# A change to a kernel

A Trainium2 kernel in Tile for eight cores. Each change is traced through the code before it is run; then its result is given, and at the end why.

## The inputs

From the reference program:

~~~python
D_MODEL = 2048
BATCH = 1
SEQ = 256
DEPTH = 2
CHUNK = 64
N_MIXERS = 2
N_ATTN_LAYERS = (DEPTH + 1) // 2
N_CONV_LAYERS = DEPTH // 2
HEAD_DIM = 64
N_Q_HEADS = D_MODEL // HEAD_DIM
N_KV_HEADS = 8
GROUPS = N_Q_HEADS // N_KV_HEADS
WINDOW = 128
WINDOW_CHUNKS = WINDOW // CHUNK
ROPE_THETA = 500000.0
ROT_DIM = HEAD_DIM // 4
ROT_HALF = ROT_DIM // 2
CONV_WIDTH = 31
D_FF = 5632
FFN_CONV_WIDTH = 3
LN_EPS = 1e-5
ALPHA = (2.0 * DEPTH) ** 0.25
BETA = (8.0 * DEPTH) ** -0.25
kernel_name = "hybrid_swa_sink_conformer_convffn_deepnorm"
_drawn_inputs = setup_float32
def setup_float32(seed: int = 0) -> dict:
    key = jax.random.key(0)
    ks = jax.random.split(key, 20)
    f32 = jnp.float32
    d, hd = D_MODEL, N_Q_HEADS * HEAD_DIM
    kvd = N_KV_HEADS * HEAD_DIM
    def nrm(k, shape, scale):
        return jax.random.normal(k, shape, f32) * scale
    return {
        "x": jax.random.normal(ks[0], (BATCH, SEQ, d), f32),
        "attn_wq": nrm(ks[1], (N_ATTN_LAYERS, d, hd), d ** -0.5),
        "attn_wk": nrm(ks[2], (N_ATTN_LAYERS, d, kvd), d ** -0.5),
        "attn_wv": nrm(ks[3], (N_ATTN_LAYERS, d, kvd), d ** -0.5 * BETA),
        "attn_wo": nrm(ks[4], (N_ATTN_LAYERS, hd, d), hd ** -0.5 * BETA),
        "attn_sinks": nrm(ks[5], (N_ATTN_LAYERS, N_Q_HEADS), 0.5),
        "conv_w_in": nrm(ks[6], (N_CONV_LAYERS, d, 2 * d), d ** -0.5),
        "conv_dw": nrm(ks[7], (N_CONV_LAYERS, CONV_WIDTH, d), CONV_WIDTH ** -0.5),
        "conv_norm_g": 1.0 + nrm(ks[8], (N_CONV_LAYERS, d), 0.02),
        "conv_norm_b": nrm(ks[9], (N_CONV_LAYERS, d), 0.02),
        "conv_w_out": nrm(ks[10], (N_CONV_LAYERS, d, d), d ** -0.5 * BETA),
        "ffn_w_up": nrm(ks[11], (DEPTH, d, 2 * D_FF), d ** -0.5),
        "ffn_dw": nrm(ks[12], (DEPTH, FFN_CONV_WIDTH, 2 * D_FF), FFN_CONV_WIDTH ** -0.5),
        "ffn_w_down": nrm(ks[13], (DEPTH, D_FF, d), D_FF ** -0.5 * BETA),
        "norm_g": 1.0 + nrm(ks[14], (DEPTH, 2, d), 0.02),
        "norm_b": nrm(ks[15], (DEPTH, 2, d), 0.02),
    }
def setup_float32(seed=0):
    import zlib
    import numpy as np
    out = dict(_drawn_inputs(seed))
    spreads = {}
    factors = {'attn_sinks': 199.414,
     'conv_norm_g': 69.848,
     'conv_norm_b': 67.961,
     'attn_wq': 3.494,
     'attn_wk': 3.481,
     'attn_wv': 2.712,
     'attn_wo': 2.69}
    for name, (base, spread) in spreads.items():
        noise = np.random.default_rng([zlib.crc32(name.encode()), seed]).standard_normal(out[name].shape)
        drawn = base * np.exp(spread * noise) if base else spread * noise
        out[name] = __import__('jax').numpy.asarray(drawn.astype(out[name].dtype))
    for name, factor in factors.items():
        out[name] = (out[name] * factor).astype(out[name].dtype)
    return out
def setup_inputs():
    return {k: jnp.asarray(v).astype(jnp.bfloat16) for k, v in setup_float32(0).items()}
~~~

## The kernel

This version passes the check below.

~~~python
import math
import numpy as np
import concourse.bass as bass
from concourse import mybir
BF = mybir.dt.bfloat16
F32 = mybir.dt.float32
I32 = mybir.dt.int32
ALU = mybir.AluOpType
ACTF = mybir.ActivationFunctionType
AXX = mybir.AxisListType.X
C8 = ("core_a", "core_b", "hbm")
GROUPS = [list(range(8))]
D = 2048
SEQ = 256
H = 128
ALPHA = (2.0 * 2) ** 0.25
EPS = 1e-5
NF = 704
def input_shard_spec():
    return {
        "attn_wq": (None, None, C8),
        "attn_wk": (None, None, C8),
        "attn_wv": (None, None, C8),
        "attn_wo": (None, None, C8),
        "attn_sinks": (None, C8),
        "conv_dw": (None, None, C8),
        "conv_norm_g": (None, C8),
        "conv_norm_b": (None, C8),
        "conv_w_out": (None, None, C8),
        "ffn_w_down": (None, C8, None),
        "norm_g": (None, None, C8),
        "norm_b": (None, None, C8),
    }
def _const_table():
    inv = 500000.0 ** (-np.arange(0, 16, 2, dtype=np.float32) / 16.0)
    ang = np.arange(SEQ, dtype=np.float32)[:, None] * inv[None, :]
    cos, sin = np.cos(ang), np.sin(ang)
    c = np.ones((128, SEQ), np.float32)
    s = np.zeros((128, SEQ), np.float32)
    rot = np.zeros((128, 128), np.float32)
    for base in (0, 64):
        for i in range(8):
            c[base + i] = cos[:, i]
            c[base + 8 + i] = cos[:, i]
            s[base + i] = sin[:, i]
            s[base + 8 + i] = sin[:, i]
            rot[base + 8 + i, base + i] = -1.0
            rot[base + i, base + 8 + i] = 1.0
    ident = np.eye(128, dtype=np.float32)
    return ident, rot, c, s
def kernel(tc, ins, outs):
    import ml_dtypes
    nc = tc.nc
    out = outs[0]
    pid = nc.sync.partition_id()
    ppid = nc.gpsimd.partition_id()
    ident_np, rot_np, c_np, s_np = _const_table()
    cst_d = nc.inline_tensor(
        np.concatenate([ident_np, rot_np], axis=1).astype(ml_dtypes.bfloat16), name="cst_ir"
    )
    cs_d = nc.inline_tensor(np.concatenate([c_np[:, 0:128], s_np[:, 0:128], c_np[:, 128:256], s_np[:, 128:256]], axis=1).astype(np.float32), name="cst_cs")
    pools = [
        tc.sbuf_pool(name="w", bufs=1),
        tc.sbuf_pool(name="act", bufs=1),
        tc.sbuf_pool(name="tmp", bufs=2),
        tc.psum_pool(name="psup", bufs=4),
        tc.psum_pool(name="psd", bufs=2),
        tc.psum_pool(name="psch", bufs=1),
    ]
    wp, ap_, tmp, psup, psd, psch = [p.__enter__() for p in pools]
    sched = tc.manual_schedule()
    sched.__enter__()
    hist = []
    def wload(dst, src):
        i = nc.sync.dma_start(out=dst, in_=src)
        if len(hist) >= 8:
            tc.add_manual_dep(
                i.ins,
                hist[-2].ins.name,
                mybir.DependencyInfo(mybir.DependencyClass.Sync, mybir.DependencyReason.DATA),
                reason="weight stream pacing",
            )
        hist.append(i)
        return i
    cst = ap_.tile([128, 256], BF, name="cst")
    wload(cst[:], cst_d[:, :])
    ident, rotT = cst[:, 0:128], cst[:, 128:256]
    x_d = ins["x"]
    xnat = [ap_.tile([128, D], BF, name=f"big{h}", tag=f"big{h}") for h in range(2)]
    wload(xnat[0][:], x_d[0, 0:128, :])
    wkv = wp.tile([128, 16, 128], BF, name="wkv", tag="cg0")
    wkd = ap_.tile([128, 16, 64], BF, name="wkd", tag="gat0")
    wvd = ap_.tile([128, 16, 64], BF, name="wvd", tag="gat1")
    wload(wkd[:], ins["attn_wk"][0].rearrange("(p k) c -> p k c", p=128))
    wload(wvd[:], ins["attn_wv"][0].rearrange("(p k) c -> p k c", p=128))
    wq = [wp.tile([128, 8, 256], BF, name=f"wq{i}", tag=f"wa{i}") for i in range(2)]
    wq_d = ins["attn_wq"][0].rearrange("(p k) c -> p k c", p=128)
    wload(wq[0][:], wq_d[:, 0:8, :])
    csl = [ap_.tile([128, 2, 128], F32, name=f"cs{h}") for h in range(2)]
    wload(csl[0][:].rearrange("p a s -> p (a s)"), cs_d[:, 0:256])
    wload(wq[1][:], wq_d[:, 8:16, :])
    wload(xnat[1][:], x_d[0, 128:256, :])
    wload(csl[1][:].rearrange("p a s -> p (a s)"), cs_d[:, 256:512])
    wo = [wp.tile([128, 8, 256], BF, name=f"wo{i}", tag=f"wa{2 + i}") for i in range(2)]
    wo_d = ins["attn_wo"][0].rearrange("(k p) c -> p k c", p=128)
    for i in range(2):
        wload(wo[i][:], wo_d[:, i * 8 : i * 8 + 8, :])
    xT = ap_.tile([128, 2, 16, 128], BF, name="xT", tag="diag")
    kT = ap_.tile([128, 320], BF, name="kT")
    vT = ap_.tile([128, 320], BF, name="vT")
    zeros = ap_.tile([128, 256], BF, name="zeros")
    c1875 = ap_.tile([128, 1], F32, name="c1875")
    sgt = [[ap_.tile([128, 9, 4], F32, name=f"sg{n}_{h}") for h in range(2)] for n in range(5)]
    nc.vector.memset(zeros[:], 0.0)
    nc.vector.memset(kT[:, 0:64], 0.0)
    nc.vector.memset(vT[:, 0:64], 0.0)
    nc.vector.memset(c1875[:], 1.875 * D)
    for t in sgt[0] + sgt[1] + sgt[2] + sgt[3] + sgt[4]:
        nc.gpsimd.memset(t[:, 8, :], 0.0)
        nc.gpsimd.memset(t[:, 8, 2:3], D * D * EPS)
    def gbuf(nm, tag):
        return [ap_.tile([128, 16, 128], BF, name=f"{nm}{h}", tag=f"{tag}{h}") for h in range(2)]
    def xbuf(nm):
        return [ap_.tile([128, 16, 130], BF, name=f"{nm}{h}", tag=f"{nm}{h}") for h in range(2)]
    xnb = {0: xbuf("xn0"), 1: xbuf("xn1"), 2: xbuf("xn2")}
    bufs = {}
    blk = {"n": 0, "sent": 0, "total": 0}
    def open_block():
        n = blk["n"]
        if n:
            assert blk["sent"] == blk["total"]
            blk["cm"].__exit__(None, None, None)
        if n == 0:
            bufs["o"] = gbuf("go", "gat")
            outs_ = [t[:] for t in bufs["o"]] + [t[:, 0:8, :] for t in sgt[0]] + [t[:, :, 2:130] for t in xnb[0]]
            total = 6
        elif n == 1:
            bufs["a0"] = gbuf("a0_", "gat")
            bufs["cg"] = [
                (wp if h == 0 else ap_).tile([128, 16, 128], BF, name=f"cg{h}", tag=f"cg{h}") for h in range(2)
            ]
            outs_ = [t[:] for t in bufs["a0"] + bufs["cg"]]
            outs_ += [t[:, 0:8, :] for t in sgt[1] + sgt[2] + sgt[3][0:1]]
            outs_ += [t[:, :, 2:130] for t in xnb[1] + xnb[2][0:1]]
            total = 14
        else:
            bufs["a1"] = gbuf("a1_", "gat")
            bufs["fin"] = [
                t[:].rearrange("p k s -> p (k s)")[:, 0:2048].rearrange("p (r f) -> p r f", r=8) for t in xnb[1]
            ]
            outs_ = [t[:] for t in bufs["a1"]] + [t[a : a + 64] for t in bufs["fin"] for a in (0, 64)] + [xnb[2][1][:, :, 2:130]]
            outs_ += [t[:, 0:8, :] for t in sgt[4] + sgt[3][1:2]]
            total = 12
        cm = tc.collective(replica_groups=GROUPS, shared_outs=outs_, sems=total)
        blk.update(n=n + 1, sent=0, total=total, cm=cm, cc=cm.__enter__())
    def send(dst, src, **pattern):
        cc, i = blk["cc"], blk["sent"]
        inc = cc.remote_dma_broadcast_einops(dst, src, remote_sem=cc.sems[i], **pattern)
        cc.wait_inc(cc.sems[i], inc, acquire=[dst])
        blk["sent"] += 1
        if blk["sent"] == blk["total"] and blk["n"] < 3:
            open_block()
    PF = "R p t s -> S p R t s"
    pq = nc.gpsimd
    sink = ap_.tile([128, 4], BF, name="sink")
    pq.dma_start(out=sink[:], in_=ins["attn_sinks"][0:1, :].broadcast_to([128, 4]))
    xs = []
    for h in range(2):
        t = ap_.tile([128, 256], BF, name=f"xs0_{h}")
        pq.dma_start(out=t[:], in_=x_d[0, h * 128 : (h + 1) * 128, bass.ds(ppid * 256, 256)])
        xs.append(t)
    pr1 = ap_.tile([66, 128], BF, name="pr1")
    pr2 = ap_.tile([82, 128], BF, name="pr2")
    fdw = ins["ffn_dw"]
    V0 = 5632
    pq.dma_start(out=pr2[62:70, :], in_=ins["norm_g"][:, :, :].rearrange("l n (t c) -> (l n) t c", c=128))
    pq.dma_start(out=pr2[70:78, :], in_=ins["norm_b"][:, :, :].rearrange("l n (t c) -> (l n) t c", c=128))
    pq.dma_start(out=pr2[78:80, :], in_=ins["conv_norm_g"][0].rearrange("(t c) -> t c", c=128))
    pq.dma_start(out=pr2[80:82, :], in_=ins["conv_norm_b"][0].rearrange("(t c) -> t c", c=128))
    pq.dma_start(out=pr2[0:62, :], in_=ins["conv_dw"][0].rearrange("j (t c) -> j t c", c=128))
    for l in range(2):
        r = l * 33
        for o, base in ((0, 0), (15, V0)):
            pq.dma_start(
                out=pr1[r + o : r + o + 15, :],
                in_=fdw[l, :, bass.ds(ppid * NF + base, 640)].rearrange("t (j c) -> t j c", c=128),
            )
        for o, base in ((0, 0), (64, V0)):
            pq.dma_start(
                out=pr1[r + 30 : r + 33, o : o + 64], in_=fdw[l, :, bass.ds(ppid * NF + base + 640, 64)]
            )
    gbr = ap_.tile([128, 2, 4, 256], BF, name="gbr")
    for i, nm_ in enumerate(("norm_g", "norm_b")):
        pq.dma_start(
            out=gbr[:, i].rearrange("p a c -> p (a c)"),
            in_=ins[nm_][:, :, :].rearrange("l n c -> (l n c)").unsqueeze(0).broadcast_to([128, 1024]),
        )
    up_w = {0: {}, 1: {}}
    def load_up(l, part):
        wu = ins["ffn_w_up"]
        if part > 0:
            c0, n, kstep = ((0, 256, 8), (256, 384, 4))[part - 1]
            step = kstep if l == 0 else kstep // 2
            for gv, base in ((0, 0), (1, V0)):
                for k in range(0, 16, kstep):
                    t = wp.tile([128, kstep, n], BF, name=f"up{l}_{c0}_{gv}_{k}", tag=f"up_{c0}_{gv}_{k}")
                    for i in range(0, kstep, step):
                        wload(
                            t[:, i : i + step, :],
                            wu[l, (k + i) * 128 : (k + i + step) * 128, bass.ds(pid * NF + base + c0, n)].rearrange(
                                "(k p) c -> p k c", p=128
                            ),
                        )
                    for kk in range(kstep):
                        up_w[l][gv, c0, k + kk] = (t, kk)
            return
        mix = wp.tile([128, 16, 128], BF, name=f"upm{l}", tag="up_mix")
        for o, base in ((0, 0), (64, V0)):
            wload(
                mix[:, :, o : o + 64],
                wu[l, :, bass.ds(pid * NF + base + 640, 64)].rearrange("(k p) c -> p k c", p=128),
            )
        up_w[l]["mix"] = mix
    def load_down(l):
        wd = ins["ffn_w_down"]
        ts = []
        for j in range(6):
            t = wp.tile([128, D], BF, name=f"dn{l}_{j}", tag=f"dn_{j}")
            if j < 5:
                for c in range(0, D, D // (l + 1)):
                    e = c + D // (l + 1)
                    wload(t[:, c:e], wd[l, j * 128 : (j + 1) * 128, c:e])
            else:
                wload(t[64:128, :], wd[l, 640:704, :])
            ts.append(t)
        return ts
    for i in range(3):
        load_up(0, i)
    dn_w = {0: load_down(0)}
    w_in = [[wp.tile([128, 8, 256], BF, name=f"w_in{a}{i}", tag=f"wa{2 * a + i}") for i in range(2)] for a in range(2)]
    for a in range(2):
        for i in range(2):
            wload(
                w_in[a][i][:],
                ins["conv_w_in"][0, i * 1024 : (i + 1) * 1024, bass.ds(pid * 256 + a * D, 256)].rearrange(
                    "(k p) c -> p k c", p=128
                ),
            )
    w_out = [wp.tile([128, 8, 256], BF, name=f"w_out{i}") for i in range(2)]
    wout_d = ins["conv_w_out"][0].rearrange("(k p) c -> p k c", p=128)
    for i in range(2):
        wload(w_out[i][:], wout_d[:, i * 8 : i * 8 + 8, :])
    pc1 = ap_.tile([128, 66], F32, name="pc1")
    pc2 = ap_.tile([128, 82], F32, name="pc2")
    def params():
        for pr, pc, n in ((pr2, pc2, 82), (pr1, pc1, 66)):
            pt = psup.tile([128, 128], BF, name="pt", tag="up")
            nc.tensor.transpose(pt[:, 0:n], pr[:], ident[0:n, 0:n])
            if n == 82:
                nc.vector.tensor_scalar(pc[:, 0:62], pt[:, 0:62], 0.5, None, op0=ALU.mult)
                nc.vector.tensor_copy(pc[:, 62:82], pt[:, 62:82])
            else:
                nc.vector.tensor_copy(pc[:], pt[:, 0:n])
    def g_col(l, n, t):
        return pc2[:, 62 + (l * 2 + n) * 2 + t : 63 + (l * 2 + n) * 2 + t]
    def b_col(l, n, t):
        return pc2[:, 70 + (l * 2 + n) * 2 + t : 71 + (l * 2 + n) * 2 + t]
    RS = math.sqrt(float(D))
    epsc = D * D * EPS
    sinkf = ap_.tile([128, 4], F32, name="sinkf8")
    qT = [ap_.tile([128, 2, 128], BF, name=f"qT{h}") for h in range(2)]
    diag_box = []
    def x_tr(h):
        xv = xnat[h][:].rearrange("p (f k) -> p f k", k=16)
        for i, kk in enumerate(range(0, 16, 4)):
            pt = psup.tile([128, 4, 128], BF, name="pt", tag="up")
            for k in range(4):
                nc.tensor.transpose(pt[:, k, :], xv[:, :, kk + k], ident)
            (nc.vector.tensor_copy if i % 2 == 0 and h == 0 else nc.scalar.copy)(xT[:, h, kk : kk + 4, :], pt[:])
    def warm(n):
        ps = psup.tile([128, 2, 128], F32, name="warm", tag="up")
        for _ in range(n):
            nc.tensor.matmul(ps[:].rearrange("p a s -> p (a s)"), zeros[:, 0:128], zeros[:], start=True, stop=True)
    def qkv_mm(h):
        ps = psup.tile([128, 3, 128], F32, name="qkvps", tag="up")
        for k in range(16):
            nc.tensor.matmul(ps[:, 2, :], wkv[:, k, :], xT[:, h, k, :], start=(k == 0), stop=(k == 15))
        pq_ = [ps, psup.tile([128, 3, 128], F32, name="qkvps2", tag="up")] if h == 0 else [ps, ps]
        if h == 0:
            for i in range(2):
                for m in range(2):
                    for k in range(8):
                        nc.tensor.matmul(
                            pq_[m][:, m, :], wq[i][:, k, m * 128 : (m + 1) * 128], xT[:, h, i * 8 + k, :],
                            start=(i == 0 and k == 0), stop=(i == 1 and k == 7),
                        )
        else:
            for m in range(2):
                for k in range(16):
                    nc.tensor.matmul(
                        ps[:, m, :], wq[k // 8][:, k % 8, m * 128 : (m + 1) * 128], xT[:, h, k, :],
                        start=(k == 0), stop=(k == 15),
                    )
        return pq_
    def qkv_raw(h, pq_):
        raw = tmp.tile([128, 3, 128], BF, name="raw", tag="t1k", bufs=3)
        t1 = tmp.tile([128, 3, 128], F32, name="rope1", tag="t2k", bufs=3)
        ct = csl[h][:, 0, :]
        s0 = 64 + h * 128
        groups = [(slice(0, 3, 2), pq_[0]), (slice(1, 2), pq_[1])] if h == 0 else [(slice(0, 3), pq_[0])]
        for m, p_ in groups:
            n = 3 if h else (2 if m.start == 0 else 1)
            nc.scalar.copy(raw[:, m, :], p_[:, m, :])
            nc.vector.tensor_mul(t1[:, m, :], p_[:, m, :], ct.unsqueeze(1).broadcast_to([128, n, 128]))
        nc.scalar.copy(vT[64:128, s0 : s0 + 128], pq_[0][64:128, 2, :])
        return raw, t1
    def qkv_rope(h, raw, t1):
        s0 = 64 + h * 128
        st = csl[h][:, 1:2, :]
        t2 = tmp.tile([128, 3, 128], F32, name="rope2", tag="t2k", bufs=3)
        rp = psch.tile([128, 3, 128], F32, name="rp", tag=f"ch{h}")
        nc.tensor.matmul(
            rp[:].rearrange("p a s -> p (a s)"), rotT, raw[:].rearrange("p a s -> p (a s)"), start=True, stop=True
        )
        nc.vector.tensor_mul(t2[:], rp[:], st.broadcast_to([128, 3, 128]))
        nc.vector.tensor_add(kT[0:64, s0 : s0 + 128], t1[0:64, 2, :], t2[0:64, 2, :])
        nc.scalar.copy(kT[64:128, s0 : s0 + 128], kT[0:64, s0 : s0 + 128])
        nc.vector.tensor_add(qT[h][:], t1[:, 0:2, :], t2[:, 0:2, :])
    class Done:
        end = None
    free = {"PE": 0, "ACT": 0, "DVE": 0, "POOL": 0}
    clock = {"end": 0}
    threads = []
    def spawn(gen, bonus):
        threads.append({"g": gen, "at": clock["end"], "bonus": bonus, "req": next(gen)})
    def start_of(th):
        eng, dur, lat = th["req"][:3]
        t = max(th["at"] + lat, free[eng.rstrip("*")])
        if len(th["req"]) > 3:
            w = th["req"][3]
            for hd, wl in w() if callable(w) else w:
                if hd.end is None:
                    return None
                t = max(t, hd.end + wl)
        return t
    def run():
        while threads:
            best = None
            for th in threads:
                t = start_of(th)
                if t is None:
                    continue
                key = t - th["bonus"] * (0.1 if th["req"][0] == "PE*" else 1)
                if best is None or key < best[0]:
                    best = (key, t, th)
            _, t, th = best
            eng, dur = th["req"][0].rstrip("*"), th["req"][1]
            free[eng] = clock["end"] = th["at"] = t + dur
            try:
                th["req"] = next(th["g"])
            except StopIteration:
                threads.remove(th)
    uph, dph = [], []
    def slot(lst, n, lat=150):
        return [(lst[-n], lat)] if len(lst) >= n else []
    def attn(h):
        yield "PE", 250, 150
        vw = tmp.tile([128, 2, 64], BF, name=f"vw{h}", bufs=1)
        pv = psch.tile([128, 2, 64], BF, name="pv", tag=f"ch{h}")
        for qc in range(2):
            c = 2 * h + qc
            nc.tensor.transpose(pv[:, qc, :], vT[64:128, 64 * c : 64 * c + 128], ident[64:128, 64:128])
        sc = [psd.tile([128, 2, 128], F32, name=f"sc{e}", tag="dps") for e in range(2)]
        for e in range(2):
            for t in range(2):
                for qc in range(2):
                    c = 2 * h + qc
                    nc.tensor.matmul(
                        sc[e][qc * 64 : (qc + 1) * 64, t, :],
                        qT[h][e * 64 : (e + 1) * 64, t, qc * 64 : (qc + 1) * 64],
                        kT[e * 64 : (e + 1) * 64, 64 * c : 64 * c + 128],
                        start=True,
                        stop=True,
                    )
        nc.scalar.copy(vw[:], pv[:])
        yield "DVE", 1400, 190
        if h == 0:
            for e in range(2):
                nc.vector.memset(sc[e][0:64, :, 0:64], -1e30)
        m = tmp.tile([128, 2, 2], F32, name="m")
        nm = tmp.tile([128, 2, 2], F32, name="nm")
        es = tmp.tile([128, 2, 2], F32, name="es")
        den = tmp.tile([128, 2, 2], F32, name="den")
        sv = sinkf[:].rearrange("p (t e) -> p e t", e=2)
        for e in range(2):
            nc.vector.tensor_reduce(m[:, e, :], sc[e][:], axis=AXX, op=ALU.max)
        nc.vector.tensor_tensor(m[:], m[:], sv, op=ALU.max)
        nc.vector.tensor_scalar(nm[:], m[:], -0.125, None, op0=ALU.mult)
        nc.vector.tensor_sub(es[:], sv, m[:])
        yield "ACT", 1500, 0
        p = tmp.tile([128, 2, 2, 128], F32, name="p", tag="t2k", bufs=3)
        for e in range(2):
            for t in range(2):
                nc.scalar.activation(
                    p[:, e, t, :], sc[e][:, t, :], ACTF.Exp, bias=nm[:, e, t : t + 1], scale=0.125,
                    accum_out=den[:, e, t : t + 1],
                )
        nc.scalar.activation(es[:], es[:], ACTF.Exp, scale=0.125)
        yield "DVE", 850 + 350 * h, 130
        nc.vector.tensor_add(den[:], den[:], es[:])
        nc.vector.reciprocal(den[:], den[:])
        pb = tmp.tile([128, 2, 2, 128], BF, name="pb", tag="t1k", bufs=3)
        for e in range(2):
            for t in range(2):
                if t == 0 or h == 1:
                    nc.vector.tensor_scalar(pb[:, e, t, :], p[:, e, t, :], den[:, e, t : t + 1], None, op0=ALU.mult)
                else:
                    nc.scalar.mul(pb[:, e, t, :], p[:, e, t, :], den[:, e, t : t + 1])
        yield "PE", 280, 300
        pT = psch.tile([128, 2, 2, 128], BF, name="pT", tag=f"ch{h}")
        for e in range(2):
            for t in range(2):
                nc.tensor.transpose(pT[:, e, t, :], pb[:, e, t, :], ident)
        yield "DVE", 200, 190
        pTs = tmp.tile([128, 2, 2, 128], BF, name="pTs", tag="t1k", bufs=3)
        nc.vector.tensor_copy(pTs[:, 0], pT[:, 0])
        nc.scalar.copy(pTs[:, 1], pT[:, 1])
        yield "PE", 110, 250
        po = psch.tile([128, 2, 128], F32, name="po", tag=f"ch{h}")
        for e in range(2):
            for t in range(2):
                for qc in range(2):
                    nc.tensor.matmul(
                        po[e * 64 : (e + 1) * 64, t, qc * 64 : (qc + 1) * 64],
                        vw[:, qc, :],
                        pTs[:, e, t, qc * 64 : (qc + 1) * 64],
                        start=True,
                        stop=True,
                    )
        yield "DVE", 200, 300
        ao = tmp.tile([128, 2, 128], BF, name=f"ao{h}", bufs=1)
        nc.vector.tensor_copy(ao[:, 0, :], po[:, 0, :])
        nc.scalar.copy(ao[:, 1, :], po[:, 1, :])
        yield "POOL", 30, 200
        g = bufs["o"][h]
        send(g[:].rearrange("p (r t) s -> p r t s", t=2), ao[:], repeat=PF)
        sent = Done()
        sent.end = clock["end"] + 900
        return g, sent
    SLOT = {(0, 0): 0, (0, 1): 1, "conv": 2, (1, 0): 3, (1, 1): 4}
    XN = {(0, 0): 0, (0, 1): 1, (1, 0): 2}
    AG = 2450
    xs_ok = [Done(), Done()]
    for d_ in xs_ok:
        d_.end = 0
    def moments(h, ps, pes, resid, key):
        st = tmp.tile([128, 4], F32, name=f"st{h}", bufs=1)
        z = tmp.tile([128, 256], F32, name=f"z{h}", bufs=1)
        junk = tmp.tile([128, 256], BF, name=f"junk{h}", bufs=1)
        got, left = Done(), [1, 1]
        def finish():
            left.pop()
            if not left:
                sg = sgt[SLOT[key]][h]
                send(sg[:, 0:8, :], st[:], repeat="R p f -> S p R f")
                got.end = clock["end"]
        def half(t):
            c = slice(t * 128, t * 128 + 128)
            if resid:
                yield "DVE", 200, 190, [(xs_ok[h], 0)]
                nc.vector.scalar_tensor_tensor(
                    z[:, c], xs[h][:, c], ALPHA, ps[:, c], op0=ALU.mult, op1=ALU.add, accum_out=st[:, t : t + 1]
                )
                yield "ACT", 290, 130
                nc.scalar.activation(junk[:, c], z[:, c], ACTF.Square, scale=RS, accum_out=st[:, 2 + t : 3 + t])
            else:
                yield "ACT", 290, 190
                nc.scalar.activation(junk[:, c], ps[:, c], ACTF.Square, scale=RS, accum_out=st[:, 2 + t : 3 + t])
                yield "DVE", 200, 0
                nc.vector.scalar_tensor_tensor(
                    z[:, c], ps[:, c], 1.0, zeros[:, c], op0=ALU.mult, op1=ALU.add, accum_out=st[:, t : t + 1]
                )
            finish()
        for t, (dur, waits, emit) in enumerate(pes):
            yield "PE", dur, 0, waits
            emit(t)
            spawn(half(t), 300)
        return z, sgt[SLOT[key]][h], got
    def ln_hat(z, sg, h, fin=None):
        sq = tmp.tile([128, 2], F32, name=f"sq{h}", bufs=1)
        v = tmp.tile([128, 4], F32, name=f"v{h}", bufs=1)
        nc.vector.tensor_reduce(
            sq[:], sg[:].rearrange("p r (f t) -> p f r t", t=2), axis=mybir.AxisListType.XY, op=ALU.add
        )
        S, Q = sq[:, 0:1], sq[:, 1:2]
        nc.vector.scalar_tensor_tensor(v[:, 0:1], S, S, Q, op0=ALU.mult, op1=ALU.subtract)
        mean = tmp.tile([128, 1], F32, name=f"mean{h}", bufs=1)
        nc.vector.tensor_scalar(mean[:], S, 1.0 / D, None, op0=ALU.mult)
        nc.vector.tensor_scalar(v[:, 1:2], v[:, 0:1], -1.0, epsc, op0=ALU.mult, op1=ALU.max)
        yi = tmp.tile([128, 1], I32, name=f"yi{h}", bufs=1)
        nc.vector.tensor_scalar(
            yi[:], v[:, 1:2].bitcast(I32), -0.5, 1597463007.0, op0=ALU.mult, op1=ALU.add
        )
        y = yi[:].bitcast(F32)
        nrm = tmp.tile([128, 4], F32, name=f"nrm{h}", bufs=1)
        hh, p, p2, r = (nrm[:, i : i + 1] for i in range(4))
        nc.vector.scalar_tensor_tensor(hh, y, y, v[:, 1:2], op0=ALU.mult, op1=ALU.mult)
        nc.vector.tensor_scalar(p, hh, 0.375 * D, -1.25 * D, op0=ALU.mult, op1=ALU.add)
        nc.vector.scalar_tensor_tensor(p2, p, hh, c1875[:], op0=ALU.mult, op1=ALU.add)
        nc.vector.tensor_tensor(r, p2, y, op=ALU.mult)
        if fin is not None:
            a = tmp.tile([128, 256], F32, name="fin1", tag="xst")
            nc.vector.scalar_tensor_tensor(
                a[:], z, mean[:], gbr[:, 0, fin, :], op0=ALU.subtract, op1=ALU.mult
            )
            o = tmp.tile([128, 256], BF, name="fin2")
            nc.vector.scalar_tensor_tensor(o[:], a[:], r, gbr[:, 1, fin, :], op0=ALU.mult, op1=ALU.add)
            return o
        xh = tmp.tile([128, 256], BF, name=f"xh{h}", bufs=1)
        nc.vector.tensor_scalar(xh[:], z, mean[:], r, op0=ALU.subtract, op1=ALU.mult)
        return xh
    def transposed(xh, h):
        pt = psch.tile([128, 2, 128], BF, name="ptr", tag=f"ch{h}")
        for t in range(2):
            nc.tensor.transpose(pt[:, t, :], xh[:, t * 128 : (t + 1) * 128], ident)
        return pt, tmp.tile([128, 2, 128], BF, name=f"oT{h}", bufs=1)
    def next_xs(h, xh, i):
        yield "DVE", 670, 400
        t = tmp.tile([128, 256], F32, name="xst")
        nx = ap_.tile([128, 256], F32, name=f"xs{h}", tag=f"xs{h}", bufs=2)
        nc.vector.tensor_mul(t[:], xh[:], gbr[:, 0, i, :])
        nc.vector.tensor_add(nx[:], t[:], gbr[:, 1, i, :])
        xs[h] = nx
        xs_ok[h].end = clock["end"]
    def resid_ln(ps, pes, l, n, h, last=False):
        z, sg, got = yield from moments(h, ps, pes, True, (l, n))
        i = l * 2 + n
        yield "DVE", 2000, 0, [(got, 2600 if (l, n, h) == (0, 0, 1) else 1050)]
        if last:
            o = ln_hat(z[:], sg, h, i)
            yield "POOL", 30, 100
            g = bufs["fin"][h]
            for a in range(2):
                send(g[a * 64 : a * 64 + 64], o[a * 64 : a * 64 + 64, :], repeat="R p f -> S p R f")
                nc.sync.dma_start(
                    out=out[0, h * 128 + a * 64 : h * 128 + a * 64 + 64, :],
                    in_=g[a * 64 : a * 64 + 64].rearrange("p r f -> p (r f)"),
                )
            return None, None
        xh = ln_hat(z[:], sg, h)
        yield "PE", 214, 150
        pt, o = transposed(xh, h)
        both = Done()
        def second():
            yield "ACT", 345, 190
            nc.scalar.activation(o[:, 1, :], pt[:, 1, :], ACTF.Identity, bias=b_col(l, n, 1), scale=g_col(l, n, 1))
            both.end = clock["end"]
        spawn(second(), 400)
        yield "DVE", 252, 190
        nc.vector.tensor_scalar(
            o[:, 0, :], pt[:, 0, :], g_col(l, n, 0), b_col(l, n, 0), op0=ALU.mult, op1=ALU.add
        )
        yield "POOL", 30, 100, [(both, 100)]
        g = xnb[XN[l, n]][h]
        send(g[:].rearrange("p (r t) s -> p r t s", t=2)[:, :, :, 2:130], o[:], repeat=PF)
        sent = Done()
        sent.end = clock["end"] + (900 if l == 0 and n == 0 else 0)
        if n == 0:
            if h == 0:
                nc.gpsimd.memset(g[:, :, 0:2], 0.0)
            else:
                nc.vector.tensor_copy(g[:, :, 0:2], xnb[XN[l, n]][0][:, :, 128:130])
        xs_ok[h] = Done()
        spawn(next_xs(h, xh, i), -200)
        return g, sent
    def proj(w, g, h, sent):
        box = []
        def emit(t):
            if t == 0:
                box.append(psch.tile([128, 256], F32, name="prj", tag=f"ch{h}"))
            for k in range(16):
                nc.tensor.matmul(
                    box[0][:, t * 128 : (t + 1) * 128], g[:, k, :], w[k // 8][:, k % 8, t * 128 : (t + 1) * 128],
                    start=(k == 0), stop=(k == 15),
                )
        return box, [(1060, [(sent, AG)], emit), (1060, [], emit)]
    diag_ok = [Done(), Done()]
    def build_diag(which):
        if which == 0:
            diag_box.append(ap_.tile([128, 2, 31, 128], BF, name="diag", tag="diag"))
        for t, j in [(t, j) for t in range(2) for j in range(31)][which::2]:
            yield ("ACT", 250, 0) if which == 0 else ("DVE", 165, 0)
            w = pc2[:, j * 2 + t : j * 2 + t + 1]
            if which == 0:
                nc.scalar.mul(diag_box[0][:, t, j, :], ident, w)
            else:
                nc.vector.tensor_scalar(diag_box[0][:, t, j, :], ident, w, None, op0=ALU.mult)
        diag_ok[which].end = clock["end"]
    done = {"up": 0, "dn": 0}
    def ffn_evac(l, j, ps, hT, psum_ok, ok):
        def col(gv, tap):
            c = l * 33 + (15 * gv + tap * 5 + j if j < 5 else 30 + tap)
            return pc1[:, c : c + 1]
        n = 2 if j < 5 else 1
        yield "ACT", 250 * n, 190
        cv = tmp.tile([128, 2, 128], F32, name="cv", bufs=4)
        sg = tmp.tile([128, 128], BF, name="sgl", bufs=4)
        if j < 5:
            vb = tmp.tile([128, 128], BF, name="vb", bufs=4)
        for gv in range(n):
            nc.scalar.mul(cv[:, gv, :], ps[:, gv, 2:130], col(gv, 2))
        yield "DVE", 526 * n, 0
        for gv in range(n):
            nc.vector.scalar_tensor_tensor(
                cv[:, gv, :], ps[:, gv, 1:129], col(gv, 1), cv[:, gv, :], op0=ALU.mult, op1=ALU.add
            )
            nc.vector.scalar_tensor_tensor(
                cv[:, 0, :] if gv == 0 else vb[:], ps[:, gv, 0:128], col(gv, 0), cv[:, gv, :],
                op0=ALU.mult, op1=ALU.add,
            )
        psum_ok.end = clock["end"]
        yield "ACT", 200, 140
        if j < 5:
            nc.scalar.activation(sg[:], cv[:, 0, :], ACTF.Silu)
        else:
            nc.scalar.activation(sg[64:128, :], cv[0:64, 0, :], ACTF.Silu)
        yield "DVE", 135, 140
        if j < 5:
            nc.vector.tensor_mul(hT[:, j, :], sg[:], vb[:])
        else:
            nc.vector.tensor_mul(hT[64:128, 5, :], sg[64:128, :], cv[64:128, 0, :])
        ok.end = clock["end"]
    def ffn(l, h, xn, sent, last=False):
        tiles = up_w[l]
        hT = ap_.tile([128, 6, 128], BF, name=f"hT{h}", tag=f"hT{h}")
        hok = [Done() for _ in range(6)]
        for j in (5, 0, 1, 2, 3, 4):
            n = 2 if j < 5 else 1
            for gv in range(n):
                if gv == 0:
                    yield "PE*", 1070, 0, lambda: slot(uph, 4) + [(sent, AG)]
                    ps = psup.tile([128, 2, 130], F32, name="ups", tag="up")
                    uph.append(Done())
                    mine = uph[-1]
                else:
                    yield "PE*", 1070, 0
                for k in range(16):
                    if j == 5:
                        w = tiles["mix"][:, k, :]
                    else:
                        c0 = 0 if j < 2 else 256
                        t, kk = tiles[(gv, c0, k)]
                        w = t[:, kk, j * 128 - c0 : (j + 1) * 128 - c0]
                    nc.tensor.matmul(ps[:, gv, :], w, xn[:, k, :], start=(k == 0), stop=(k == 15))
            spawn(ffn_evac(l, j, ps, hT, mine, hok[j]), 0)
            done[l, j] = done.get((l, j), 0) + 1
            if l == 0 and done[l, j] == 2 and j in (1, 4, 5):
                load_up(1, {5: 0, 1: 1, 4: 2}[j])
        part = ap_.tile([128, 2, 8, 128], BF, name=f"part{h}", tag=f"big{h}")
        wd = dn_w[l]
        pushed = [Done(), Done()]
        left = [2, 2]
        def dmm(ps, q, j):
            r = slice(0, 128) if j < 5 else slice(64, 128)
            w = wd[j][r, :].rearrange("p (r t c) -> p t r c", t=2, c=128)[:, q // 2, (q % 2) * 4 : (q % 2) * 4 + 4, :]
            nc.tensor.matmul(ps[:], hT[r, j, :], w, start=(j == 5), stop=(j == 4))
        def evac(q, ps, psum_ok):
            yield ("DVE", 560, 190) if q % 2 == 0 else ("ACT", 490, 190)
            (nc.vector.tensor_copy if q % 2 == 0 else nc.scalar.copy)(
                part[:, q // 2, (q % 2) * 4 : (q % 2) * 4 + 4, :], ps[:]
            )
            psum_ok.end = clock["end"]
            t = q // 2
            left[t] -= 1
            if left[t] == 0:
                ab = bufs[f"a{l}"][h]
                send(ab[:, t * 8 : t * 8 + 8, :], part[:, t], rearrange="R p S f -> S p R f")
                pushed[t].end = clock["end"]
        def bank():
            dph.append(Done())
            return psd.tile([128, 4, 128], F32, name="dps", tag="dps"), dph[-1]
        yield "PE*", 2630, 0, lambda: slot(dph, 2) + slot(dph, 1) + [(hok[j], 150) for j in (5, 0, 1, 2, 3)]
        dps = [bank() for _ in range(2)]
        for q in range(2):
            for j in (5, 0, 1, 2, 3):
                dmm(dps[q][0], q, j)
        yield "PE*", 526, 0, [(hok[4], 150)]
        for q in range(2):
            dmm(dps[q][0], q, 4)
            spawn(evac(q, *dps[q]), 0)
        for q in (2, 3):
            yield "PE*", 1580, 0, lambda: slot(dph, 2)
            d = bank()
            for j in (5, 0, 1, 2, 3, 4):
                dmm(d[0], q, j)
            spawn(evac(q, *d), 200)
        done["dn"] += 1
        if done["dn"] == 2:
            dn_w[1] = load_down(1)
        y = psch.tile([128, 2, 128], F32, name="ysum", tag=f"ch{h}")
        def ysum(t):
            ab = bufs[f"a{l}"][h]
            for r in range(8):
                nc.tensor.matmul(y[:, t, :], ident, ab[:, t * 8 + r, :], start=(r == 0), stop=(r == 7))
        pes = [(530, [(pushed[t], 1900)], ysum) for t in range(2)]
        res = yield from resid_ln(y[:].rearrange("p t c -> p (t c)"), pes, l, 1, h, last)
        return res
    uT = {}
    def conv_mod(h, xn, sent):
        u = ap_.tile([128, 2, 158], BF, name=f"u{h}")
        uok = [Done(), Done()]
        def glu(t, ps, psum_ok):
            yield "ACT", 200, 190
            th = tmp.tile([128, 128], F32, name="th")
            nc.scalar.activation(th[:], ps[:, 1, 0:128], ACTF.Tanh, scale=0.5)
            yield "DVE", 263, 140
            nc.vector.scalar_tensor_tensor(
                u[:, t, 30:158], th[:], 1.0, ps[:, 0, 0:128], op0=ALU.add, op1=ALU.mult
            )
            psum_ok.end = uok[t].end = clock["end"]
        for t in range(2):
            yield "PE", 2130, 0, lambda: slot(uph, 4) + [(sent, AG)]
            ps = psup.tile([128, 2, 130], F32, name="glu", tag="up")
            uph.append(Done())
            for a in (1, 0):
                for k in range(16):
                    nc.tensor.matmul(
                        ps[:, a, 0:128], w_in[a][k // 8][:, k % 8, t * 128 : (t + 1) * 128], xn[:, k, 2:130],
                        start=(k == 0), stop=(k == 15),
                    )
            if t == 0:
                if h == 0:
                    nc.gpsimd.memset(u[:, :, 0:30], 0.0)
                else:
                    nc.vector.tensor_copy(u[:, :, 0:30], uT[0][:, :, 128:158])
                uT[h] = u
            spawn(glu(t, ps, uph[-1]), 300)
        dps = psch.tile([128, 256], F32, name="dwps", tag=f"ch{h}")
        def dw(t):
            for j in range(31):
                nc.tensor.matmul(
                    dps[:, t * 128 : (t + 1) * 128], u[:, t, j : j + 128], diag_box[0][:, t, j, :],
                    start=(j == 0), stop=(j == 30),
                )
        pes = [(2060, [(uok[t], 150), (diag_ok[0], 150), (diag_ok[1], 150)], dw) for t in range(2)]
        z, sg, got = yield from moments(h, dps, pes, False, "conv")
        yield "DVE", 2000, 0, [(got, 1050)]
        xh = ln_hat(z[:], sg, h)
        yield "PE", 214, 150
        pt, o = transposed(xh, h)
        yield "ACT", 690, 190
        for t in range(2):
            nc.scalar.activation(
                o[:, t, :], pt[:, t, :], ACTF.Silu, bias=pc2[:, 80 + t : 81 + t], scale=pc2[:, 78 + t : 79 + t]
            )
        yield "POOL", 30, 100
        g = bufs["cg"][h]
        send(g[:].rearrange("p (r t) s -> p r t s", t=2), o[:], repeat=PF)
        sent = Done()
        sent.end = clock["end"]
        box, pes = proj(w_out, g, h, sent)
        res = yield from project_ln(box, pes, 1, 0, h)
        return res
    def project_ln(box, pes, l, n, h):
        ps = Lazy(box)
        res = yield from resid_ln(ps, pes, l, n, h)
        return res
    class Lazy:
        def __init__(self, box):
            self.box = box
        def __getitem__(self, k):
            return self.box[0][k]
    def chain(h):
        if h == 1:
            yield "PE", 3300, 0
            pq1 = qkv_mm(1)
            yield "ACT", 530, 190
            rt = qkv_raw(1, pq1)
            yield "PE", 200, 0
            qkv_rope(1, *rt)
            yield "DVE", 1000, 190
        g, sent = yield from attn(h)
        if h == 0:
            yield "DVE", 500, 300
            params()
            yield "PE*", 2600, 0
            warm(13)
        box, pes = proj(wo, g, h, sent)
        xn, sent = yield from project_ln(box, pes, 0, 0, h)
        if h == 0:
            for i in range(2):
                spawn(build_diag(i), -600)
        xn, sent = yield from ffn(0, h, xn, sent)
        xn, sent = yield from conv_mod(h, xn, sent)
        yield from ffn(1, h, xn, sent, last=True)
    open_block()
    warm(14)
    x_tr(0)
    for i, (d_, s_) in enumerate(((0, wkd), (64, wvd))):
        nc.vector.tensor_copy(wkv[:, :, d_ : d_ + 64], s_[:])
    pq0 = qkv_mm(0)
    rt0 = qkv_raw(0, pq0)
    qkv_rope(0, *rt0)
    x_tr(1)
    nc.vector.tensor_scalar(sinkf[:], sink[:], 8.0, None, op0=ALU.mult)
    spawn(chain(0), 1000)
    spawn(chain(1), 500)
    run()
    blk["cm"].__exit__(None, None, None)
    sched.__exit__(None, None, None)
    for p in reversed(pools):
        p.__exit__(None, None, None)
~~~

## The check

Each version is built for the chip and then run in the instruction-level simulator with its race detector on. The run must end, and the outputs must be finite and agree with the reference within bounds. A version can fail by a data race, a semaphore race, a deadlock, NaN or inf, wrong values, a read of memory that it has not written, or a refusal by the build. The simulator fills memory that was never written with NaN and refuses most reads of bytes that still belong to an earlier tile. Tile gives a tile its slot at its first write; tiles of one tag take their slots in the order in which the code first writes them, while other ready work may be reordered; a deadlock over slots is found when the kernel is built. The race detector takes semaphore waits and drains, with what follows from them, as order. Queue order serves between TensorE's matmuls and transposes, except in the row-tile case below; on another engine it does not order a compute instruction's write after an earlier compute instruction's read, whatever the distance. It also counts as data races, when nothing orders them, two engines on one PSUM bank and 32-partition quadrant, reads included; two matmuls from different row tiles of one tiling mode into one bank and quadrant; and two Pool instructions in which different Q7 cores both read or both write the same 16 partitions, the cores being counted from each operand's start partition. A wait on an engine's compute instruction covers its earlier compute instructions. Most reads of SBUF or PSUM bytes last written under another tensor's name are refused, padding included.

## Change 1, to the kernel above

~~~diff
--- before.py
+++ after.py
@@ -71,12 +71,12 @@
     sched = tc.manual_schedule()
     sched.__enter__()
     hist = []
-    def wload(dst, src):
+    def wload(dst, src, depth=2):
         i = nc.sync.dma_start(out=dst, in_=src)
         if len(hist) >= 8:
             tc.add_manual_dep(
                 i.ins,
-                hist[-2].ins.name,
+                hist[-depth].ins.name,
                 mybir.DependencyInfo(mybir.DependencyClass.Sync, mybir.DependencyReason.DATA),
                 reason="weight stream pacing",
             )
@@ -112,6 +112,8 @@
     c1875 = ap_.tile([128, 1], F32, name="c1875")
     sgt = [[ap_.tile([128, 9, 4], F32, name=f"sg{n}_{h}") for h in range(2)] for n in range(5)]
     nc.vector.memset(zeros[:], 0.0)
+    ones = ap_.tile([1, 128], BF, name="ones")
+    nc.gpsimd.memset(ones[:], 1.0)
     nc.vector.memset(kT[:, 0:64], 0.0)
     nc.vector.memset(vT[:, 0:64], 0.0)
     nc.vector.memset(c1875[:], 1.875 * D)
@@ -190,37 +192,27 @@
                 out=pr1[r + 30 : r + 33, o : o + 64], in_=fdw[l, :, bass.ds(ppid * NF + base + 640, 64)]
             )
     gbr = ap_.tile([128, 2, 4, 256], BF, name="gbr")
+    grow = ap_.tile([1, 2, 1024], BF, name="grow")
     for i, nm_ in enumerate(("norm_g", "norm_b")):
-        pq.dma_start(
-            out=gbr[:, i].rearrange("p a c -> p (a c)"),
-            in_=ins[nm_][:, :, :].rearrange("l n c -> (l n c)").unsqueeze(0).broadcast_to([128, 1024]),
-        )
+        pq.dma_start(out=grow[:, i, :], in_=ins[nm_][:, :, :].rearrange("l n c -> (l n c)").unsqueeze(0))
     up_w = {0: {}, 1: {}}
     def load_up(l, part):
         wu = ins["ffn_w_up"]
-        if part > 0:
-            c0, n, kstep = ((0, 256, 8), (256, 384, 4))[part - 1]
-            step = kstep if l == 0 else kstep // 2
+        c0, n, kstep = ((0, 256, 8), (256, 448, 4))[part]
+        step = kstep if l == 0 else kstep // 2
+        for k in range(0, 16, kstep):
+            t = wp.tile([128, 2, kstep, n], BF, name=f"up{l}_{c0}_{k}", tag=f"up_{c0}_{k}")
             for gv, base in ((0, 0), (1, V0)):
-                for k in range(0, 16, kstep):
-                    t = wp.tile([128, kstep, n], BF, name=f"up{l}_{c0}_{gv}_{k}", tag=f"up_{c0}_{gv}_{k}")
-                    for i in range(0, kstep, step):
-                        wload(
-                            t[:, i : i + step, :],
-                            wu[l, (k + i) * 128 : (k + i + step) * 128, bass.ds(pid * NF + base + c0, n)].rearrange(
-                                "(k p) c -> p k c", p=128
-                            ),
-                        )
-                    for kk in range(kstep):
-                        up_w[l][gv, c0, k + kk] = (t, kk)
-            return
-        mix = wp.tile([128, 16, 128], BF, name=f"upm{l}", tag="up_mix")
-        for o, base in ((0, 0), (64, V0)):
-            wload(
-                mix[:, :, o : o + 64],
-                wu[l, :, bass.ds(pid * NF + base + 640, 64)].rearrange("(k p) c -> p k c", p=128),
-            )
-        up_w[l]["mix"] = mix
+                for i in range(0, kstep, step):
+                    wload(
+                        t[:, gv, i : i + step, :],
+                        wu[l, (k + i) * 128 : (k + i + step) * 128, bass.ds(pid * NF + base + c0, n)].rearrange(
+                            "(k p) c -> p k c", p=128
+                        ),
+                        3 if l == 0 and part == 1 else 2,
+                    )
+            for kk in range(kstep):
+                up_w[l][c0, k + kk] = (t, kk)
     def load_down(l):
         wd = ins["ffn_w_down"]
         ts = []
@@ -229,12 +221,12 @@
             if j < 5:
                 for c in range(0, D, D // (l + 1)):
                     e = c + D // (l + 1)
-                    wload(t[:, c:e], wd[l, j * 128 : (j + 1) * 128, c:e])
+                    wload(t[:, c:e], wd[l, j * 128 : (j + 1) * 128, c:e], 3 - l)
             else:
                 wload(t[64:128, :], wd[l, 640:704, :])
             ts.append(t)
         return ts
-    for i in range(3):
+    for i in range(2):
         load_up(0, i)
     dn_w = {0: load_down(0)}
     w_in = [[wp.tile([128, 8, 256], BF, name=f"w_in{a}{i}", tag=f"wa{2 * a + i}") for i in range(2)] for a in range(2)]
@@ -634,7 +626,8 @@
         tiles = up_w[l]
         hT = ap_.tile([128, 6, 128], BF, name=f"hT{h}", tag=f"hT{h}")
         hok = [Done() for _ in range(6)]
-        for j in (5, 0, 1, 2, 3, 4):
+        order = (0, 1, 2, 3, 4, 5) if l == 0 else (0, 1, 5, 2, 3, 4)
+        for j in order:
             n = 2 if j < 5 else 1
             for gv in range(n):
                 if gv == 0:
@@ -645,25 +638,29 @@
                 else:
                     yield "PE*", 1070, 0
                 for k in range(16):
+                    c0 = 0 if j < 2 else 256
+                    t, kk = tiles[c0, k]
                     if j == 5:
-                        w = tiles["mix"][:, k, :]
+                        w = t[:, :, kk, 384:448]
                     else:
-                        c0 = 0 if j < 2 else 256
-                        t, kk = tiles[(gv, c0, k)]
-                        w = t[:, kk, j * 128 - c0 : (j + 1) * 128 - c0]
+                        w = t[:, gv, kk, j * 128 - c0 : (j + 1) * 128 - c0]
                     nc.tensor.matmul(ps[:, gv, :], w, xn[:, k, :], start=(k == 0), stop=(k == 15))
             spawn(ffn_evac(l, j, ps, hT, mine, hok[j]), 0)
             done[l, j] = done.get((l, j), 0) + 1
-            if l == 0 and done[l, j] == 2 and j in (1, 4, 5):
-                load_up(1, {5: 0, 1: 1, 4: 2}[j])
+            if l == 0 and done[l, j] == 2 and j in (1, 5):
+                load_up(1, j // 4)
         part = ap_.tile([128, 2, 8, 128], BF, name=f"part{h}", tag=f"big{h}")
         wd = dn_w[l]
         pushed = [Done(), Done()]
+        w_ok = []
+        if (l, h) == (0, 0):
+            w_ok = [(Done(), 36000)]
+            w_ok[0][0].end = 0
         left = [2, 2]
         def dmm(ps, q, j):
             r = slice(0, 128) if j < 5 else slice(64, 128)
             w = wd[j][r, :].rearrange("p (r t c) -> p t r c", t=2, c=128)[:, q // 2, (q % 2) * 4 : (q % 2) * 4 + 4, :]
-            nc.tensor.matmul(ps[:], hT[r, j, :], w, start=(j == 5), stop=(j == 4))
+            nc.tensor.matmul(ps[:], hT[r, j, :], w, start=(j == order[0]), stop=(j == order[5]))
         def evac(q, ps, psum_ok):
             yield ("DVE", 560, 190) if q % 2 == 0 else ("ACT", 490, 190)
             (nc.vector.tensor_copy if q % 2 == 0 else nc.scalar.copy)(
@@ -679,19 +676,19 @@
         def bank():
             dph.append(Done())
             return psd.tile([128, 4, 128], F32, name="dps", tag="dps"), dph[-1]
-        yield "PE*", 2630, 0, lambda: slot(dph, 2) + slot(dph, 1) + [(hok[j], 150) for j in (5, 0, 1, 2, 3)]
+        yield "PE*", 2630, 0, lambda: slot(dph, 2) + slot(dph, 1) + [(hok[j], 150) for j in order[:5]] + w_ok
         dps = [bank() for _ in range(2)]
         for q in range(2):
-            for j in (5, 0, 1, 2, 3):
+            for j in order[:5]:
                 dmm(dps[q][0], q, j)
-        yield "PE*", 526, 0, [(hok[4], 150)]
+        yield "PE*", 526, 0, [(hok[order[5]], 150)]
         for q in range(2):
-            dmm(dps[q][0], q, 4)
+            dmm(dps[q][0], q, order[5])
             spawn(evac(q, *dps[q]), 0)
         for q in (2, 3):
             yield "PE*", 1580, 0, lambda: slot(dph, 2)
             d = bank()
-            for j in (5, 0, 1, 2, 3, 4):
+            for j in order:
                 dmm(d[0], q, j)
             spawn(evac(q, *d), 200)
         done["dn"] += 1
@@ -770,6 +767,16 @@
             self.box = box
         def __getitem__(self, k):
             return self.box[0][k]
+    def spread(i):
+        yield "PE", 430, 0, lambda: slot(uph, 4)
+        ps = psup.tile([128, 512], F32, name="gb", tag="up")
+        uph.append(Done())
+        mine = uph[-1]
+        src = grow[:].rearrange("p a c -> p (a c)")[:, i * 512 : (i + 1) * 512]
+        nc.tensor.matmul(ps[:], ones[:], src, start=True, stop=True)
+        yield "ACT", 490, 190
+        nc.scalar.copy(gbr[:].rearrange("p a b c -> p (a b c)")[:, i * 512 : (i + 1) * 512], ps[:])
+        mine.end = clock["end"]
     def chain(h):
         if h == 1:
             yield "PE", 3300, 0
@@ -783,6 +790,8 @@
         if h == 0:
             yield "DVE", 500, 300
             params()
+            for i in range(4):
+                spawn(spread(i), -300)
             yield "PE*", 2600, 0
             warm(13)
         box, pes = proj(wo, g, h, sent)
~~~

### Trace

1. Hunks, in order.
 - `wload` gains `depth=2`; the pacing edge goes to `hist[-depth]`.
 - New `ones` [1,128] BF, set by a Pool memset.
 - `gbr` loses its two broadcast DMAs; `grow` [1,2,1024] BF is loaded on the Pool queue instead.
 - `load_up` has two parts instead of three. Tiles are [128,2,kstep,n], tags `up_0_k` and `up_256_k`; tag `up_mix` goes.
 - `load_down` passes depth `3 - l`; the first load loop is `range(2)`.
 - `ffn` uses `order`, a new index into `tiles`, a strided `w` for j=5, new reload triggers, `w_ok`, and new start/stop flags in `dmm`.
 - `spread(i)`: a PSUM "up" tile, one K=1 matmul and a ScalarE copy into `gbr`; four are spawned after `params()`.

2. Pacing. Could `hist[-3]` index past the list or leave data unordered? The guard is `len(hist) >= 8`, and depth is 3 or 2. The edge only throttles; readers still wait on their own DMA through Tile. Closed.

3. Up columns. Part 1 has c0=256, n=448, so it covers 256..703, all of NF=704. For j=2: `t[:, gv, kk, 0:128]`. For j=4: 256:384. For j=5: 384:448, which is columns 640..703. Part 0, kstep 8, k=0 and 8, n=256, serves j=0,1. Keys `(c0, k+kk)` cover k=0..15 in both parts. The loop writes both `gv` halves before the tile is read; at l=1, step is 4 or 2 and i covers kstep. No byte is left unwritten.

4. The j=5 stationary operand is `t[:, :, kk, 384:448]`: [128,2,64], a step of 4*448=1792 elements between halves, then 64 contiguous. Is it legal? Partitions come from dim 0 alone and later dims are element steps, as the Trainium skill's SBUF page states; 1792 fits 16 bits and stays in the tile's row. It gives 128 columns, gate in 0:64 and value in 64:128, the same layout as the old `mix`, so `ffn_evac` with `col(0, tap)` still matches. The skill's column-step bound for fast weight load concerns the step between columns and does not mention a two-level pattern; some doubt stays about the builder.

5. SBUF, bytes per partition, padded to 32.
 - `w`: cg0 4096, wa 16384, up 16384+28672, dn 24576, w_out 8192 = 98304 (the up total is unchanged: 24576+4096=28672).
 - `act` before the change: cst 512, big 8192, gat 8192, cs 2048, diag 15872, kT/vT 1280, zeros 512, c1875 32, sgt 1600, xn 24960, cg1 4096, sink 32, xs0_ 1024, pr 512, gbr 4096, pc 640, sinkf 32, qT 1024, xs 4096, u 1280, hT 3072 = 83104. New: 256+4096, giving 87456.
 - `tmp`: t1k 3072, t2k 6144, vw 512, m/nm/es/den 256, ao 1024, st 64, z 2048, junk 1024, sq..nrm 320, xst 2048, fin2 1024, xh 1024, oT 1024, cv 4096, sgl 1024, vb 1024, th 1024 = 26752.
 - Sum 212512 against about 208 KiB. It fits by about 300 bytes; the limit is given only as about 208 KiB, so a small risk remains.

6. `spread` operands. `ones[:]` is K=1, M=128 on partition 0; the source is `grow` [1,512] on partition 0; the output [128,512] F32 is exactly one 2 KiB bank. bf16 times 1.0 in fp32 is exact, and ScalarE copies it to bf16 SBUF. Flat index a*1024+b*256+c is the same in `grow` and `gbr`, and i=0..3 covers all 2048. `grow` is written whole by two DMAs of [1,1024], `ones` by one memset, all emitted earlier. `start=True` overwrites. Closed.

7. Is `gbr` read before the spreads are emitted? The first reader is `next_xs` of chain 0. Running the list scheduler by hand: chain 0's `send` ends near 6870, `params` 7170-7670, `warm` on PE 7670-10270, `proj` to 12390. The spreads have key t+300. Chain 1's two attention PE steps go first, to 13420; then the four spreads take PE 13420-15140. Chain 0's `ln_hat` ends 16250 and its transposes start 16400. The last spread's copy has key about 15810; `next_xs` waits 400 after a POOL step near 17000. So every `gbr` write precedes the first read in emission, with more than 1000 to spare, and Tile adds the wait.

8. PSUM "up", four slots. Before the spreads: two `pt` and a `warm`, whose readers are already emitted. Four spreads take four slots and append four `uph` entries. The first `ups` waits by `slot(uph, 4)` for the entry four back to have `end`, set only after the copy is emitted. No write waits on a release that lies behind it on PE. Two engines in one bank are kept apart by Tile's same-bank dependency. No cycle.

9. Reload triggers. `done[0,1] == 2` calls part 0: order at l=0 is 0,1,..., so both halves have finished j=0 and 1, the only readers of `up_0_k`. `done[0,5] == 2` gives `5//4 = 1`: j=5 is last, so 2,3,4 are done too. No old reader follows the new writes. `up_w[1]` must be filled before ffn(1,0); the old last trigger, j=4, was also the last of its order, so the point hardly moves.

10. `w_ok`: end 0 plus 36000. Can it flip the chains, so that chain 1 reads `uT[0]` too early? Chain 0's up groups run about 20600-32900. Chain 1's inputs arrive near 29800, so it takes three groups, 32884-36094. Then chain 0's key is 35994 against chain 1's 36044, and chain 0 goes. Chain 0's down matmuls finish by about 43000 and `xn1[0]` goes out near 50500; chain 1 still owes seven up groups and its own down pass, ending about 56600. Chain 0 stays ahead, and sends fall in the same blocks. The j=5 trigger near 50300 comes long before ffn(1,0), which sits behind the convolution.

11. `dmm`. l=0: start at j=0, stop at j=5; l=1: start at 0, stop at 4. All five of `order[:5]` are waited for, then `hok[order[5]]`. The first j=0 matmul covers 128 partitions by 512 columns, clearing and writing the whole bank; the rest add. j=5 uses rows 64:128 (K=64) and j<5 use K=128: different tiling modes, not two row tiles of one mode, and TensorE matmuls complete in program order per the TensorE page. j=5 reads only `hT[64:128, 5]`, which `ffn_evac` writes. In the split first stage, banks 0 and 1 take j=0..4 and later j=5 each, with separate banks, so neither start clears the other.

12. Pool: the new memset starts at partition 0, like the other Pool memsets, so no two cores meet. The removed broadcast DMAs carried only `gbr`'s own waits.

13. Weighing. No certain fault was found. The riskiest new access is the strided weight `t[:, :, kk, 384:448]`, closed by the layout [128,2,kstep,n] and the in-row step; next is the SBUF margin of about 300 bytes, closed by the sum in step 5. A build refusal is the only residual. Forecast: it passes.

Verdict before the run: it passes the check (chance of passing: 78 in 100).

### Result

The version was refused by the build.

~~~text
AssertionError: matmul: the stationary operand (lhsT) lowers to [[3584, 128], [1792, 2], [1, 64]], which must be a [K, M] pattern with exactly one free dimension (got 3 dims including the partition dim); slice or rearrange lhsT so its free dims merge (the compiler back end: "RHS AP can only have one free dimension")
~~~

## Trying a fix

The message refuses a stationary operand of three dims. Its [3584, 128] is the partition dim of an `up_256_k` tile, since 2*4*448 = 3584. Its [1792, 2] is the step 4*448 between the gate and value halves, and [1, 64] is the slice `384:448`. So the line is `w = t[:, :, kk, 384:448]`, set off when the change dropped the contiguous `mix` tile. Step 4 of the trace had the numbers but judged the in-row step enough. Outside DoubleRow, each matmul's stationary operand needs one free dimension. Because 64 columns lie 1792 elements apart, no slice merges them. Two matmuls of 64 columns, with outputs on partitions 0:64 and 64:128, keep the merged tiles and loads; rearranging the tile would split the value loads. The new `ones[:]` and the other printed stationary operands have one free dimension.

~~~diff
--- before.py
+++ after.py
@@ -642,8 +642,12 @@
                     t, kk = tiles[c0, k]
                     if j == 5:
-                        w = t[:, :, kk, 384:448]
+                        for a in range(2):
+                            nc.tensor.matmul(
+                                ps[a * 64 : (a + 1) * 64, 0, :], t[:, a, kk, 384:448], xn[:, k, :],
+                                start=(k == 0), stop=(k == 15),
+                            )
                     else:
                         w = t[:, gv, kk, j * 128 - c0 : (j + 1) * 128 - c0]
-                    nc.tensor.matmul(ps[:, gv, :], w, xn[:, k, :], start=(k == 0), stop=(k == 15))
+                        nc.tensor.matmul(ps[:, gv, :], w, xn[:, k, :], start=(k == 0), stop=(k == 15))
             spawn(ffn_evac(l, j, ps, hT, mine, hok[j]), 0)
             done[l, j] = done.get((l, j), 0) + 1
~~~

Each operand becomes [128, 64] with one free dimension. The two interleaved groups use different quadrants of one bank, so neither start clears the other, and both use all 128 rows. The attention's `po` matmuls already write 64 columns to either half this way. Group j=5 now has 32 matmuls; no space is added. The refusal may have hidden the SBUF total of 212512 bytes against about 212992, or a fault around `spread`. A pass remains likely. Chance of passing: 83 in 100.

The patched version passed the check.

The pass confirms that two matmuls of one free dimension each are accepted, and that neither the SBUF total nor `spread` hid a second fault under this check; the patched version was not run on a chip. The patch cures the fault and adds no wait. It gives up the single 128-column operand: j = 5 takes 32 matmuls per call of `ffn`, while its `yield "PE*", 1070` is unchanged. The other place is the layout in `load_up`.

## Why change 1 failed

The deciding rule comes from the message: outside DoubleRow, a stationary operand must be a [K, M] pattern with exactly one free dimension. Two free dims, each of more than one element, merge only where the outer step equals the inner count times the inner step, here 64 times 1. Before the change, two DMAs per layer laid the gate and value columns side by side in `mix`, so its slice was already one run. The build refused the failing version, so nothing of it reached a chip.

The trace in hindsight. Step 4 met the deciding line and wrote the pattern correctly. It then passed it on partition placement, the 16-bit step and the row bound, rules that admit an access pattern in general, and left the doubt about "a two-level pattern" open. What a stationary operand may be was assumed. Every stationary operand in the first kernel has one free dim; the down weights, which have two, are the moving operand. That was a hint, though the printed code states no such rule.

Step 13 then called that line closed by the in-row step, which does not bear on the number of free dims. The same step already named a build refusal as the residual risk. Steps 3 and 5 hold for coverage and space: the patched version keeps the tiles and loads that they counted, and it passed.

To carry over. When a change cuts a matmul's stationary operand out of a tile with an extra middle dimension, write its pattern as step and count pairs and check that the free dims merge into one: here the outer step, 1792, would have to be 64.
